# A change to a kernel

A Trainium2 kernel in raw Bass. Each change is traced through the code before it is run; then its result is given, and at the end why.

## The inputs

From the reference program:

~~~python
D_MODEL = 1024
BATCH = 1
SEQ = 512
DEPTH = 2
GRID_W = 64
CTX_LEN = 256
HEAD_DIM = 64
N_HEADS_TOTAL = D_MODEL // HEAD_DIM
A_HEADS = N_HEADS_TOTAL // 2
A_KV_HEADS = A_HEADS // 4
A_REP = A_HEADS // A_KV_HEADS
B_HEADS = N_HEADS_TOTAL // 4
C_HEADS = N_HEADS_TOTAL // 4
DIFF_DIM = HEAD_DIM // 2
WIN_H_MAX = 8
WIN_W = 16
Q_BLOCK = 128
FFN_DIM = ((8 * D_MODEL // 3 + 127) // 128) * 128
ROPE_THETA = 10000.0
EPS = 1e-6
IN_SIZES = (A_HEADS * HEAD_DIM, A_KV_HEADS * HEAD_DIM, A_KV_HEADS * HEAD_DIM,
            B_HEADS * HEAD_DIM, B_HEADS * HEAD_DIM, B_HEADS * HEAD_DIM,
            C_HEADS * HEAD_DIM, C_HEADS * HEAD_DIM, C_HEADS * HEAD_DIM)
IN_COLS = A_HEADS * HEAD_DIM + 2 * A_KV_HEADS * HEAD_DIM + 3 * B_HEADS * HEAD_DIM + 3 * C_HEADS * HEAD_DIM
CHUNK = 64
QBLOCK = 128
MIX_WIDTH = D_MODEL
CONV_WIDTH = MIX_WIDTH // 4
CONV_K = 3
ATT_WIDTH = (MIX_WIDTH - CONV_WIDTH) // 2
DSA_HEADS = ATT_WIDTH // HEAD_DIM
ROPE_DIM = HEAD_DIM // 4
def setup_inputs(seed=0):
    out = dict(first_inputs(seed))
    for name, value in second_inputs(seed + 1).items():
        if name != "x":
            out[name + "_2"] = value
    return out
def setup_inputs(seed=0):
    import zlib
    import numpy as np
    out = dict(_drawn_inputs(seed))
    spreads = {}
    factors = {'b_ada': 3.048,
     'g_norm1': 8.0,
     'gq_a': 8.0,
     'gk_a': 8.0,
     'gq_b': 8.0,
     'gk_b': 8.0,
     'rpb_b': 8.0,
     'gq_c': 8.0,
     'gk_c': 8.0,
     'lambda_q1': 8.0,
     'lambda_k1': 8.0,
     'lambda_q2': 8.0,
     'lambda_k2': 6.825,
     'g_subln': 21.672,
     'g_norm2': 8.0,
     'conv_b': 8.0,
     'rel_bias_2': 3.241}
    for name, (base, spread) in spreads.items():
        noise = np.random.default_rng([zlib.crc32(name.encode()), seed]).standard_normal(out[name].shape)
        drawn = base * np.exp(spread * noise) if base else spread * noise
        out[name] = __import__('jax').numpy.asarray(drawn.astype(out[name].dtype))
    for name, factor in factors.items():
        out[name] = (out[name] * factor).astype(out[name].dtype)
    return out
~~~

## The kernel

This version passes the check below. Parts that the changes do not touch are left out, as marked.

~~~python
import math
from contextlib import ExitStack
import numpy as np
import concourse.bass as bass
from concourse import mybir
F32 = mybir.dt.float32
F32R = mybir.dt.float32r
I32 = mybir.dt.int32
ALU = mybir.AluOpType
ACT = mybir.ActivationFunctionType
AX = mybir.AxisListType
P = 128
D = 1024
KT = D // P
SEQ = 512
CTX = 256
MEM = 256
DEPTH = 2
GRID_W = 64
HEAD = 64
# ... lines 21 to 23 left out
FT = FFN // P
# ... lines 25 to 33 left out
NRAW = 3
NSPLIT = 3
AHEAD = 2
def axial_tables(dim):
# ... lines 38 to 40 left out
    row, col = (t // GRID_W).astype(np.float32), (t % GRID_W).astype(np.float32)
# ... lines 42 to 98 left out
                add(("qkv", s, l), "w_in", l, 0, KT, tile["pieces"])
# ... lines 100 to 142 left out
def qkv_tiles(stream, layer):
    only_kv = stream == "c" and layer == DEPTH - 1
    tiles = []
# ... lines 146 to 157 left out
    for n, c in enumerate((640, 1280, 1408, 2048, 2176)):
        tiles.append(dict(kind="v", col=n * P, pieces=[(0, P, c)]))
    if stream == "c":
# ... lines 161 to 166 stand in the diff
    t += [dict(kind="qk", slot=4 + m, rope=2, scale=1.0, pieces=[(0, P, 1280 + P * m)]) for m in range(2)]
    t.append(dict(kind="qk", slot=6, rope=2, scale=1.0, pieces=[(32 * j, 32, 1536) for j in range(4)]))
    t.append(dict(kind="dv", pieces=[(0, 64, 1216), (64, 64, 1568)]))
    t += [dict(kind="plain", slot=7 + m, scale=0.125, pieces=[(0, P, 1576 + P * m)]) for m in range(3)]
    t += [dict(kind="plain", slot=10 + m, scale=1.0, pieces=[(0, P, 1960 + P * m)]) for m in range(3)]
    t += [dict(kind="v", col=m * P, pieces=[(0, P, 2344 + P * m)]) for m in range(3)]
# ... lines 173 to 178 stand in the diff
SIN_MAX = 3.1415925
def build(nc, A, out, counts):
    ctx = ExitStack()
# ... lines 182 to 186 left out
    def mark(name, key, by=1):
        totals[name] = totals.get(name, 0) + by
        assert (name, key) not in marked, (name, key)
        marked.add((name, key))
        counts[name, key] = totals[name]
        return sems[name], by
    def at(name, key):
        if strict:
            return sems[name], counts[name, key]
        return sems[name], counts.get((name, key), 1)
    marked = set()
    strict = bool(counts)
    with ctx:
        def sb(name, shape, dt=F32, where=ctx):
            return where.enter_context(nc.sbuf_tensor(name, shape, dt))
# ... lines 202 to 205 left out
        RAW = sb("w_raw", [P, NRAW, KT, P])
        WH = sb("w_hi", [P, NSPLIT, KT, P], F32R)
        WL = sb("w_lo", [P, NSPLIT, KT, P], F32R)
        ACC = sb("acc", [P, SEQ])
        RSTD = sb("rstd", [P, SEQ])
        WORK = sb("work", [P, 2304])
        PACK = sb("const_sb", [P, 8 * P + 64 + 2])
        PRM = sb("params", [P, NGRP, P])
# ... lines 214 to 221 stand in the diff
        GSUB = sb("g_sub", [P, 2, HEAD])
        RELC = sb("rel_const", [P, 12])
# ... lines 224 to 231 left out
        PS = ctx.enter_context(nc.psum_tensor("psum", [P, 8, 512], F32))
        IDENT, MEAN, BLK64, BLK32, PAIR, HALF_D, HALF_I, CAUSAL = (PACK[:, i * P:(i + 1) * P] for i in range(8))
# ... lines 234 to 236 left out
        SQ = [WORK[:, 512 * i:512 * i + 512] for i in range(2)]
# ... lines 238 to 245 left out
        ph = ExitStack()
        XN = sb("x_nat", [P, 6, D], where=ph)
# ... lines 248 to 253 stand in the diff
        VN = sb("v_nat", [P, 6, 640], where=ph)
        TB = sb("win_bias", [P, B_HEADS, 14, GRID_W], where=ph)
        ROPE = sb("rope_1", [P, 4, SEQ], where=ph)
        PT = sb("probs_t", [P, 2, 6 * P], where=ph)
        ON = sb("o_nat", [P, 2, D], where=ph)
        ph.close()
        ph = ExitStack()
# ... lines 261 to 265 left out
        ph = ExitStack()
        QK2 = sb("qk_t_2", [P, 19, SEQ], where=ph)
        VN2 = sb("v_nat_2", [P, 4, 384], where=ph)
        DV = sb("dv_nat", [P, 4, P], where=ph)
# ... lines 270 to 277 left out
        ph = ExitStack()
        MQ = sb("mem_q_t", [P, KT, SEQ], where=ph)
        MK = sb("mem_k_t", [P, KT, MEM], where=ph)
        MV = sb("mem_v", [P, 2, D], where=ph)
        MH = sb("mem_hi", [P, KT, MEM], F32R, where=ph)
        ML = sb("mem_lo", [P, KT, MEM], F32R, where=ph)
# ... lines 284 to 286 left out
        ph = ExitStack()
        OUTS = sb("out_nat", [P, 4, D], where=ph)
        ph.close()
        RPB_PAD = nc.dram_tensor("rpb_pad", (120, 64, P), F32).ap()
        REL_PAD = nc.dram_tensor("rel_pad", (12, P, 384), F32).ap()
# ... lines 292 to 298 stand in the diff
                     "probs_turned_b", "pt_copied_a", "pt_copied_b", "pv_done", "o_step", "sub_std", "o_turned_a",
                     "o_turned_b", "o_hi", "o_lo", "resid", "mid_ready", "conv_step", "silu_ready", "prod_ready", "hid_hi",
# ... lines 301 to 303 left out
        block = ctx.enter_context(nc.Block())
        @block.sync
# ... lines 306 to 312 stand in the diff
                    sp.dma_start(RAW[:, c % NRAW, 0:nk, dst:dst + width], w).then_inc(
                        *mark(f"w_loaded{c % NRAW}", key, 16))
# ... lines 315 to 326 stand in the diff
            nk = SEQ + CTX if stream == "x" else CTX
            k0 = 0 if stream == "x" else SEQ
            vt = range(6) if stream == "x" else range(4, 6)
            q0 = 0 if stream == "x" else SEQ
            for t in tiles:
                qc = slice(q0 + t * P, q0 + (t + 1) * P)
                def one(slot_q, slot_k, part, rows):
                    return [(QK[part:part + rows, slot_q, qc], QK[part:part + rows, slot_k, k0:k0 + nk])]
# ... lines 335 to 341 stand in the diff
                    part = 64 * (h % 2)
                    adds = []
                    if stream == "x":
# ... lines 345 to 357 stand in the diff
            return dict(units=units, groups=groups, PT=PT, ON=ON, tiles=8, first=0)
        def attention_units_2(layer):
            units, groups = [], []
            for t in range(4):
                nk = P * (t + 1)
                qc = slice(t * P, (t + 1) * P)
                for h in range(6):
                    part = 64 * (h % 2)
                    units.append(dict(maps=[[(QK2[part:part + 64, 7 + h // 2, qc], QK2[part:part + 64, 10 + h // 2, 0:nk])]],
                                      nk=nk,
# ... lines 368 to 381 stand in the diff
            return dict(units=units, groups=groups, PT=PT2, ON=ON2, tiles=6, first=2)
# ... lines 383 to 411 left out
        def _(pe):
# ... lines 413 to 417 left out
            def product(out_ap, lhs, rhs, nk):
                for k in range(nk):
                    for n, (a, b) in enumerate(((0, 0), (0, 1), (1, 0))):
                        m = pe.matmul(out_ap, lhs(a, k), rhs(b, k), start=(k == 0 and n == 0),
                                      stop=(k == nk - 1 and n == 2))
                return m
            def weights(c):
                w = (WH[:, c % NSPLIT], WL[:, c % NSPLIT])
                pe.wait_ge(*at("w_lo", c))
                return w
            def tile_t(c, out_ap, acts, T, nk=KT):
# ... lines 429 to 440 stand in the diff
                    for half in range(2):
                        b = (2 * i + half) % 8
                        if 2 * i + half >= 8:
                            pe.wait_ge(*at("turned_taken", (S, 2 * i + half - 8)))
                        for k in range(4):
                            m = pe.transpose(PS[:, b, k * P:(k + 1) * P], XN[:, i, (4 * half + k) * P:(4 * half + k + 1) * P],
                                             IDENT)
                        m.then_inc(*mark("turned", (S, 2 * i + half)))
            def stat(S, T, bank=0):
# ... lines 450 to 473 stand in the diff
                            pe.wait_ge(*at("qk_step", (S, j, "norm")))
                        else:
                            pe.wait_ge(*at("raw_copied", (S, j)))
                        prev = [m for m in range(j) if tiles[m]["kind"] == "qk" and tiles[m]["rope"] is not None
# ... lines 478 to 480 left out
                        dst, off = (QK, SEQ if S[1] == "c" else 0) if len(S) > 2 else (QK2, 0)
# ... lines 482 to 488 left out
            def attend(att):
                S, units, groups, PTt, ONt = att["S"], att["units"], att["groups"], att["PT"], att["ON"]
                uses, order = att["uses"], att["order"]
                def bank_free(use, part, sem_u, sem_t):
                    prev = use - 1
                    while prev >= 0:
                        kind, idx = order[prev]
                        if kind == "tile" or part == "a" or units[idx]["nk"] > 512:
                            pe.wait_ge(*(at(sem_t, (S, idx, part)) if kind == "tile" else at(sem_u, (S, idx))))
                            return
                        prev -= 1
                for i in range(len(units) + 4):
# ... lines 501 to 531 left out
                    if 0 <= j < len(units):
                        u = units[j]
                        pe.wait_ge(*at("pt_copied_a", (S, j)))
                        if u["nk"] > 512:
                            pe.wait_ge(*at("pt_copied_b", (S, j)))
# ... lines 537 to 544 stand in the diff
                    j = i - 4
                    if 0 <= j < len(units) and units[j].get("tile_last"):
# ... lines 547 to 550 left out
                        for k in range(att["tiles"]):
# ... lines 552 to 584 left out
            for g in range(NGRP):
                m = pe.transpose(PS[:, 6 + g // 4, (g % 4) * P:(g % 4 + 1) * P], PROWS[:, g, :], IDENT)
            m.then_inc(*mark("turned", "params"))
# ... lines 588 to 598 stand in the diff
                    stat(("n1", s, l), TOKENS[s])
                    stage_end()
                    project(("qkv", s, l), qkv_tiles(s, l), FIRST["qkv", s, l], TOKENS[s], {0: PAIR, 2: PAIR})
# ... lines 602 to 615 left out
            for l in range(DEPTH):
# ... lines 617 to 626 left out
                attend(number_attention(("att2", l), attention_units_2(l)))
                stage_end()
# ... lines 629 to 643 stand in the diff
                attend(number_attention(("att3", l), attention_units_3()))
                stage_end()
                out_proj(("mem_out", l), FIRST["mem_out", l], SEQ)
# ... lines 647 to 657 left out
        def _(act):
# ... lines 659 to 663 left out
            def split(c):
                nk = CHUNKS[c][3]
                act.wait_ge(*at(f"w_loaded{c % NRAW}", c))
                if c >= NSPLIT:
                    act.wait_ge(*at("w_used", c - NSPLIT))
                nc.scalar.activation(WH[:, c % NSPLIT, 0:nk, :], RAW[:, c % NRAW, 0:nk, :], ACT.Copy).then_inc(
                    *mark("w_hi", c))
            def split_ahead(c):
                if c + AHEAD < len(CHUNKS):
                    split(c + AHEAD)
            def rows_in():
                act.wait_ge(*at("zeroed", "rows"))
# ... lines 676 to 681 left out
                for name, (c0, n) in PCOL.items():
# ... lines 683 to 686 left out
                    while a < c0 + n:
                        b = min(c0 + n, (a // P + 1) * P)
                        act.dma_start(PROWS[a % P:a % P + b - a, a // P, :], v[a - c0:b - c0, :]).then_inc(
# ... lines 690 to 702 left out
            def norm(S, src, T, bias):
                for k in range(KT):
                    if k >= 2:
                        act.wait_ge(*at("sum_step", (S, max(k - 2, 1))))
                    nc.scalar.activation(SQ[k % 2][:, 0:T], src[:, k, 0:T], ACT.Square).then_inc(
# ... lines 708 to 716 left out
            def project(S, tiles, c0, T, dst, off):
                n = len(tiles)
                for i in range(n + 1):
                    if i < n:
# ... lines 721 to 735 stand in the diff
                        if j >= 2 and "blk" in tiles[j - 2]:
                            act.wait_ge(*at("qk_step", (S, j - 2, "norm")))
                        nc.scalar.activation(TMP[j % 2][:, 0:T], PS[:, 4 + j % 2, 0:T], ACT.Sqrt,
                                             bias=EPSC[:, 0:1], scale=1.0 / (64, 32)[tiles[j]["blk"]]).then_inc(
# ... lines 740 to 743 left out
            def attend(att):
                S, units, groups, PTt = att["S"], att["units"], att["groups"], att["PT"]
                owner = {s: u for u, unit in enumerate(units) for s in unit["sub"]}
                for i in range(len(units) + 5):
                    if i < len(units):
                        u = units[i]
                        for m, s in enumerate(u["sub"]):
# ... lines 751 to 756 left out
                            nc.scalar.activation(
# ... lines 758 to 760 left out
                                accum_out=SUMS[:, u["group"] % 2, 8 * m + u["head"]:8 * m + u["head"] + 1]).then_inc(
                                    *mark("exp_done", (S, s)))
                    j = i - 1
                    if 0 <= j < len(units):
# ... lines 765 to 769 left out
                        nc.scalar.activation(PTt[:, j % 2, 0:w], PS[:, 4, 0:w], ACT.Copy).then_inc(
                            *mark("pt_copied_a", (S, j)))
                    j = i - 3
                    if 0 <= j < len(units) and units[j]["last"] and groups[units[j]["group"]]["diff"]:
                        g = units[j]["group"]
                        act.wait_ge(*at("o_step", (S, g, "ss")))
                        nc.scalar.activation(SSQ[:, 1, :], SSQ[:, 0, :], ACT.Sqrt, bias=EPSC[:, 0:1],
                                             scale=1.0 / HEAD).then_inc(*mark("sub_std", (S, g)))
# ... lines 778 to 785 left out
            def ffn(S, c0, T, l, groups, parts):
# ... lines 787 to 793 left out
                def silu(q):
# ... lines 795 to 805 left out
                for n, step in enumerate(steps):
# ... lines 807 to 813 left out
                    if parts == 2:
                        i = part * FT + q
                        nc.scalar.activation((MU, MG)[part][:, q % 3, 0:T], PS[:, lin_bank(up), 0:T], ACT.Identity,
                                             bias=prm("conv_b", l * 2 * FT + i),
                                             scale=prm("conv_w", l * 6 * FT + 2 * FT + i)).then_inc(
# ... lines 819 to 836 left out
            def layer_norm(S, mem=None):
                if mem is not None:
                    nc.scalar.activation(MH[:, :, :], CT[:, :, :], ACT.Copy).then_inc(*mark("mem_hi_made", mem))
                for k in range(KT):
# ... lines 841 to 843 left out
                    nc.scalar.activation(SQ[k % 2], XT[:, k, :], ACT.Square).then_inc(*mark("sq_ready", (S, k)))
# ... lines 845 to 848 left out
                for k in range(KT):
                    act.wait_ge(*at("norm_mid", (S, k)))
                    nc.scalar.activation(XT[:, k, :], TMP[k % 2], ACT.Identity,
                                         bias=prm(name + "_b_2", S[1] * KT + k)).then_inc(*mark("x_ready", (S, k)))
                    act.wait_ge(*at("x_ready", (S, k)))
                    nc.scalar.activation(HH[:, k, :], XT[:, k, :], ACT.Copy).then_inc(*mark("h_hi", (S, k)))
# ... lines 855 to 860 left out
            for l in range(DEPTH):
                act.dma_start(GSUB[:, l, :], A["g_subln"][l:l + 1, :].broadcast_to([P, HEAD])).then_inc(
# ... lines 863 to 869 left out
            act.wait_ge(*at("zeroed", "rel"))
            act.dma_start(RPB_PAD, RPBR[:, :].unsqueeze(1).broadcast_to([120, 64, P])).then_inc(
# ... lines 872 to 892 stand in the diff
                    act.dma_start(ROPE[:, i, :], A["const_rope"][:, i, :]).then_inc(
                        *mark("tab_in", ("rope", l) if i == 3 else (l, i), 16))
                for part in range(2):
                    for h in range(B_HEADS):
                        row = (l * B_HEADS + h) * 15 + 1 - part
                        act.dma_start(TB[64 * part:64 * part + 64, h, :, :],
                                      bass.AP(RPB_PAD.tensor, row * 64 * P + 63, [[P - 1, 64], [64 * P, 14], [1, 64]])
                                      ).then_inc(*mark("tab_in", ("win", l) if (part, h) == (1, 3) else (l, part, "w", h), 16))
# ... lines 901 to 903 left out
                    project(("qkv", s, l), qkv_tiles(s, l), FIRST["qkv", s, l], TOKENS[s], QK, SEQ if s == "c" else 0)
# ... lines 905 to 918 left out
            for k in range(KT):
                nc.scalar.activation(HH[:, k, :], XT[:, k, :], ACT.Copy).then_inc(*mark("h_hi", ("x", k)))
            stage_end()
            for l in range(DEPTH):
                act.dma_start(POSI[:, :], A["positions_2"][0:1, :].broadcast_to([P, SEQ])).then_inc(
                    *mark("tab_in", ("pos", l), 16))
                for h in range(6):
                    act.dma_start(TBK[:, h, :], bass.AP(REL_PAD.tensor, (l * 6 + h) * P * 384 + 127, [[383, P], [1, 256]])
                                  ).then_inc(*mark("bias2_in", (l, h), 16))
# ... lines 928 to 932 left out
                for m in range(2):
                    act.wait_ge(*at("cv_step", (l, m, "y")))
                    nc.scalar.activation(HH[:, m, :], TMP[m], ACT.Copy).then_inc(*mark("cv_hi", (l, m)))
                for n, (t, h) in enumerate(INDEX_STEPS):
# ... lines 937 to 939 left out
                    nc.scalar.activation(SQ[n % 2][:, 0:(t + 1) * P], PS[:, n % 2, 0:(t + 1) * P], ACT.Relu).then_inc(
# ... lines 941 to 943 left out
                stage_end()
# ... lines 945 to 952 stand in the diff
                    nc.scalar.activation(MQ[:, n, :], PS[:, lin_bank(n), :], ACT.Copy, scale=1.0 / 16).then_inc(
                        *mark("raw_copied", (("mem_q", l), n)))
# ... lines 955 to 963 left out
            for i in range(8):
                act.wait_ge(*at("out_turned", i))
                nc.scalar.activation(OUTS[:, i // 2, 512 * (i % 2):512 * (i % 2) + 512], PS[:, i, :], ACT.Copy).then_inc(
# ... lines 967 to 973 left out
        def _(dve):
# ... lines 975 to 979 left out
            def own(name, key, ins):
                ins.then_inc(*mark(name, key))
                dve.wait_ge(*at(name, key))
            def lo(name, key, out_ap, full, hi):
                nc.vector.tensor_tensor(out_ap, full, hi.bitcast(F32), ALU.subtract).then_inc(*mark(name, key))
# ... lines 985 to 1000 left out
            def norm(S, src, T, gain, bias):
                add_up(S, lambda k: SQ[k % 2][:, 0:T], lambda k: dve.wait_ge(*at("sq_ready", (S, k))), T)
# ... lines 1003 to 1017 left out
            def project(S, tiles, c0, T, dst, off, tables, v_dst):
                n = len(tiles)
                rotated = []
                for i in range(n + 2):
                    j = i - 1
                    if 0 <= j < n and "blk" in tiles[j]:
# ... lines 1024 to 1026 left out
                        dve.wait_ge(*at("blk_std", (S, j)))
                        own("qk_step", (S, j, "recip"), nc.vector.reciprocal(r, r))
                        dve.wait_ge(*at("raw_copied", (S, j)))
# ... lines 1030 to 1032 left out
                    if 0 <= j < n and tiles[j]["kind"] == "qk" and tiles[j]["rope"] is not None:
# ... lines 1034 to 1040 left out
                        rotated.append(j)
                        nc.vector.tensor_tensor(r, PS[:, 6 + j % 2, 0:T], tables[:, t["rope"] + 1, 0:T], ALU.mult).then_inc(
# ... lines 1043 to 1052 stand in the diff
                    dve.wait_ge(*at("resid", prev))
                if gate is not None:
                    i = nc.vector.scalar_tensor_tensor(x[:, k, 0:T], ps, gate, x[:, k, 0:T], ALU.mult, ALU.add)
# ... lines 1056 to 1061 left out
            def attend(att):
                S, units, groups, PTt, ONt = att["S"], att["units"], att["groups"], att["PT"], att["ON"]
                for i in range(len(units) + 5):
                    if i < len(units):
                        u = units[i]
                        for s in u["sub"]:
                            ps = PS[:, 2 * (s % 2):2 * (s % 2) + 2, :].rearrange("p b c -> p (b c)")
                            dve.wait_ge(*at("scores_done", (S, s)))
                            for n, (a, b, bias) in enumerate(u["adds"]):
                                if bias.shape[1] == 1:
                                    ins = nc.vector.tensor_scalar(ps[:, a:b], ps[:, a:b], bias, None, ALU.add)
                                else:
                                    ins = nc.vector.tensor_tensor(ps[:, a:b], ps[:, a:b], bias, ALU.add)
                                own("bias_step", (S, s, n), ins)
                            nc.vector.tensor_reduce(NMAX[:, s % 4:s % 4 + 1], ps[:, 0:u["nk"]], AX.X, ALU.max,
                                                    negate=True).then_inc(*mark("neg_max", (S, s)))
# ... lines 1078 to 1099 left out
                    if 0 <= j < len(units) and units[j]["last"]:
# ... lines 1101 to 1103 left out
                        nh, dv = gr["heads"], gr["dv"]
# ... lines 1105 to 1118 left out
                    if 0 <= j < len(units) and units[j]["last"] and groups[units[j]["group"]]["diff"]:
# ... lines 1120 to 1122 left out
                        nh, dv = gr["heads"], gr["dv"]
# ... lines 1124 to 1137 left out
            def ffn(S, c0, T, l, groups, parts, x, gate):
                total = sum(n for _, n in groups)
                place = [(g, j) for g, (_, n) in enumerate(groups) for j in range(n)]
                def product(q):
                    if parts == 2:
                        dve.wait_ge(*at("silu_ready", (S, q)))
                        nc.vector.tensor_tensor(MG[:, q % 3, 0:T], MG[:, q % 3, 0:T], MU[:, q % 3, 0:T],
                                                ALU.mult).then_inc(*mark("prod_ready", (S, q)))
                    else:
                        dve.wait_ge(*at("mid_ready", (S, q)))
                        if q >= 3:
                            dve.wait_ge(*at("hid_lo", (S, q - 3)))
                        nc.vector.tensor_tensor(MG[:, q % 3, 0:T], MU[:, q % 3, 0:T], MU[:, q % 3, 0:T],
                                                ALU.mult).then_inc(*mark("prod_ready", (S, q)))
# ... lines 1152 to 1156 left out
                for n, step in enumerate(ffn_steps(groups, parts)):
# ... lines 1158 to 1164 left out
                    if parts == 2:
                        i = l * 6 * FT + part * FT + q
                        m = (MU, MG)[part]
                        ps = PS[:, lin_bank(up), 0:T]
# ... lines 1169 to 1190 left out
            def layer_norm(S, mem=None):
# ... lines 1192 to 1202 left out
                for k in range(KT + 1):
                    if k < KT:
                        if k >= 2:
                            dve.wait_ge(*at("x_ready", (S, k - 2)))
# ... lines 1207 to 1212 left out
            nc.vector.memset(PROWS[:, NGRP - 1, :], 0.0).then_inc(*mark("zeroed", "prows"))
            nc.vector.memset(RPBR[:, :], 0.0).then_inc(*mark("zeroed", "rpb"))
            nc.vector.memset(RELR[:, :], 0.0).then_inc(*mark("zeroed", "rows"))
            nc.vector.memset(EPSC[:, 0:1], EPS).then_inc(*mark("zeroed", "eps"))
            nc.vector.memset(EPSC[:, 1:2], LN_EPS).then_inc(*mark("zeroed", "ln_eps"))
# ... lines 1218 to 1220 left out
            dve.wait_ge(*at("turned", "params"))
# ... lines 1222 to 1225 left out
            dve.wait_ge(*at("turned_taken", "params"))
            dve.wait_ge(*at("param_step", "prm"))
            for i, scale in enumerate((0.125, 1.0, 0.125, 1.0, 32.0 ** -0.5, 1.0)):
                src = prm_range("gains", 0, 12).rearrange("p (l i) -> p l i", i=6)[:, :, i]
                nc.vector.tensor_scalar(HG[:, :, i], src, scale, None, ALU.mult).then_inc(*mark("param_step", ("hg", i)))
# ... lines 1231 to 1233 left out
                own("param_step", ("lam_prod", l), nc.vector.tensor_tensor(prod[:, l], v[:, :, 0, :], v[:, :, 1, :], ALU.mult))
                nc.vector.tensor_reduce(LAM[:, l, 2:4], prod[:, l], AX.X, ALU.add).then_inc(
                    *mark("param_step", "lam_sum" if l else ("lam_sum", l)))
            dve.wait_ge(*at("param_act", "lam_exp"))
            for l in range(DEPTH):
                lam_init = 0.8 - 0.6 * math.exp(-0.3 * l)
                own("param_step", ("lam_diff", l), nc.vector.tensor_tensor(LAM[:, l, 3:4], LAM[:, l, 1:2], LAM[:, l, 0:1],
                                                                          ALU.subtract))
                own("param_step", ("neg_lam", l), nc.vector.tensor_scalar(LAM[:, l, 2:3], LAM[:, l, 3:4], -lam_init, None,
# ... lines 1243 to 1254 stand in the diff
                for w, name in enumerate(("g_norm1", "g_norm2")):
                    for s in range(2):
# ... lines 1257 to 1260 left out
            for l in range(DEPTH):
                for s in ("c", "x"):
# ... lines 1263 to 1266 left out
                    if si:
                        dve.wait_ge(*at("tab_in", ("win", l)))
# ... lines 1269 to 1273 left out
                    project(("qkv", s, l), qkv_tiles(s, l), FIRST["qkv", s, l], TOKENS[s], QK, SEQ if si else 0, ROPE,
                            lambda t: VN[:, t0:t0 + nt, t["col"]:t["col"] + P])
# ... lines 1276 to 1296 left out
            for l in range(DEPTH):
# ... lines 1298 to 1330 left out
                dve.wait_ge(*at("bias2_in", (l, 5)))
# ... lines 1332 to 1357 left out
                stage_end()
# ... lines 1359 to 1372 stand in the diff
                out_proj(("mem_out", l), FIRST["mem_out", l], SEQ, XT, lambda k: None)
                stage_end()
# ... lines 1375 to 1402 left out
~~~

## The check

Each version is built for the chip and then run in the instruction-level simulator with its race detector on. The run must end, and the outputs must be finite and agree with the reference within bounds. A version can fail by a data race, a semaphore race, a deadlock, NaN or inf, wrong values, a read of memory that it has not written, or a refusal by the build. The simulator fills memory that was never written with NaN and refuses most reads of bytes that still belong to an earlier tile. The race detector takes semaphore waits and drains, with what follows from them, as order. Queue order serves between TensorE's matmuls and transposes, except in the row-tile case below; on another engine it does not order a compute instruction's write after an earlier compute instruction's read, whatever the distance. It also counts as data races, when nothing orders them, two engines on one PSUM bank and 32-partition quadrant, reads included; two matmuls from different row tiles of one tiling mode into one bank and quadrant; and two Pool instructions in which different Q7 cores both read or both write the same 16 partitions, the cores being counted from each operand's start partition. A wait on an engine's compute instruction covers its earlier compute instructions. Most reads of SBUF or PSUM bytes last written under another tensor's name are refused, padding included.

## Change 1, to the kernel above

~~~diff
--- before.py
+++ after.py
@@ -161,6 +161,11 @@
         for t in tiles:
             t["rope"] = None
     return tiles
+def is_value(tile):
+    return tile["kind"] in ("v", "dv")
+def aux_before(tiles, j):
+    before = [m for m in range(j) if m % 2 == j % 2 and ("blk" in tiles[m] or is_value(tiles[m]))]
+    return before[-1] if before else None
 def mixer_tiles():
     t = [dict(kind="qk", slot=m, rope=0, scale=0.125, pieces=[(0, P, 768 + P * m)]) for m in range(3)]
     t.append(dict(kind="qk", slot=3, rope=0, scale=1.0, pieces=[(0, 64, 1152), (64, 64, 1152)]))
@@ -173,6 +178,8 @@
     t += [dict(kind="plain", slot=13 + m, scale=1.0, pieces=[(0, P, P * m)]) for m in range(6)]
     return t
 CHUNKS, FIRST = weight_chunks()
+def is_split(c):
+    return CHUNKS[c][0] != "w_ada"
 INDEX_STEPS = [(t, h) for t in range(1, 4) for h in range(8)]
 ROUND = 12582912.0
 TWO_PI_PARTS = (6.28125, float(np.float32(0.00193500518798828125)), 2 * math.pi - 6.28125 - 0.00193500518798828125)
@@ -214,8 +221,6 @@
         MOD = sb("mod", [P, DEPTH, 48, 2])
         GMOD = sb("gain_mod", [P, DEPTH, 2, 2, KT])
         SILU = sb("silu_c", [P, KT, 2])
-        SILUH = sb("silu_hi", [P, KT, 2], F32R)
-        SILUL = sb("silu_lo", [P, KT, 2], F32R)
         HG = sb("head_gain", [P, 2, 6])
         LAMV = sb("lam_vec", [P, 2, 4, 32])
         LAM = sb("lam", [P, 2, 4])
@@ -248,6 +253,9 @@
         PROWS = sb("param_rows", [P, NGRP, P], where=ph)
         RPBR = sb("rpb_rows", [120, P], where=ph)
         RELR = sb("rel_rows", [12, 384], where=ph)
+        ph.close()
+        ph = ExitStack()
+        MROW = sb("mod_rows_sb", [2, 2 * 6 * D], where=ph)
         ph.close()
         ph = ExitStack()
         QK = sb("qk_t", [P, 13, SEQ + CTX], where=ph)
@@ -292,7 +300,7 @@
         for i in range(NRAW):
             sem(f"w_loaded{i}")
         for name in ("w_hi", "w_lo", "w_used", "stage_end", "consts_in", "rows_in", "acts_in", "mem_in", "bias_in",
-                     "tab_in", "bias2_in", "pad_written", "zeroed", "x_ready", "mem_hi_made", "mem_lo_made", "turned", "turned_taken", "param_step", "param_act",
+                     "tab_in", "bias2_in", "pad_written", "zeroed", "x_ready", "mod_rows", "v_turned", "mem_hi_made", "mem_lo_made", "turned", "turned_taken", "param_step", "param_act",
                      "ada_done", "sq_ready", "sum_step", "stat_done", "std_ready", "norm_step", "norm_mid", "h_hi", "h_lo",
                      "lin_done", "raw_copied", "raw_squared", "v_copied", "blk_done", "blk_std", "qk_step",
                      "rot_done", "rope_step", "scores_done", "bias_step", "neg_max", "exp_done", "mix_step", "probs_turned_a",
@@ -306,7 +314,7 @@
         def _(sp):
             for c, (name, layer, k0, nk, pieces) in enumerate(CHUNKS):
                 if c >= NRAW:
-                    sp.wait_ge(*at("w_lo", c - NRAW))
+                    sp.wait_ge(*at("w_lo" if is_split(c - NRAW) else "w_used", c - NRAW))
                 for n, (dst, width, src) in enumerate(pieces):
                     w = A[name][layer, k0 * P:(k0 + nk) * P, src:src + width].rearrange("(k p) n -> p k n", p=P)
                     key = c if n == len(pieces) - 1 else (c, n)
@@ -315,12 +323,17 @@
         @block.gpsimd
         def _(pool):
             for c, (_, _, _, nk, _) in enumerate(CHUNKS):
+                if not is_split(c):
+                    continue
                 pool.wait_ge(*at("w_hi", c))
                 nc.gpsimd.tensor_tensor(WL[:, c % NSPLIT, 0:nk, :], RAW[:, c % NRAW, 0:nk, :],
                                         WH[:, c % NSPLIT, 0:nk, :].bitcast(F32), ALU.subtract).then_inc(
                                             *mark("w_lo", c))
         def lin_bank(i):
             return i % 4
+        def wide(values, col, head):
+            fits = col + P <= values.shape[1] and (head + 2) * HEAD <= 512
+            return values[:, col:col + (P if fits else HEAD)]
         def attention_units_1(stream, layer):
             units, groups = [], []
             tiles = range(4) if stream == "x" else range(2)
@@ -335,7 +348,7 @@
                 for h in range(8):
                     part, slot = 64 * (h // 4), h % 4
                     units.append(dict(maps=[one(slot, 4, part, 64)], nk=nk, adds=[],
-                                      v=[VN[:, j, 64 * (h // 4):64 * (h // 4) + 64] for j in vt],
+                                      v=[wide(VN[:, j, :], 64 * (h // 4), h) for j in vt],
                                       t=t, group=len(groups), head=h, dv=64, last=h == 7))
                 groups.append(dict(heads=8, dv=64, col=0, diff=False))
                 for h in range(4):
@@ -345,13 +358,13 @@
                         bias = TB[:, h, 6 - 2 * t:14 - 2 * t, :].rearrange("p a b -> p (a b)")
                         adds = [(0, SEQ, bias)]
                     units.append(dict(maps=[one(5 + h // 2, 7 + h // 2, part, 64)], nk=nk, adds=adds,
-                                      v=[VN[:, j, P + 64 * h:P + 64 * h + 64] for j in vt],
+                                      v=[wide(VN[:, j, :], P + 64 * h, h) for j in vt],
                                       t=t, group=len(groups), head=h, dv=64, last=h == 3))
                 groups.append(dict(heads=4, dv=64, col=512, diff=False))
                 for h in range(4):
                     part = 64 * (h % 2)
                     units.append(dict(maps=[one(9 + h // 2, 11 + h // 2, part + 32 * m, 32) for m in range(2)],
-                                      nk=nk, adds=[], v=[VN[:, j, 384 + 64 * h:448 + 64 * h] for j in vt],
+                                      nk=nk, adds=[], v=[wide(VN[:, j, :], 384 + 64 * h, h) for j in vt],
                                       t=t, group=len(groups), head=h, dv=64, last=h == 3))
                 groups.append(dict(heads=4, dv=64, col=768, diff=True, layer=layer))
                 units[-1]["tile_last"] = True
@@ -368,14 +381,14 @@
                                       adds=([(0, P, TBK[:, h, P:2 * P])] if t == 0 else
                                             ([(0, nk - 2 * P, RELC[:, layer * 6 + h:layer * 6 + h + 1])] if t > 1 else [])
                                             + [(nk - 2 * P, nk, TBK[:, h, :])]),
-                                      v=[VN2[:, j, 64 * h:64 * h + 64] for j in range(t + 1)],
+                                      v=[wide(VN2[:, j, :], 64 * h, h) for j in range(t + 1)],
                                       t=t, group=len(groups), head=h, dv=64, last=h == 5))
                 groups.append(dict(heads=6, dv=64, col=384, diff=False))
                 for h in range(6):
                     part = 64 * (h % 2)
                     units.append(dict(maps=[[(QK2[part:part + 64, h // 2, qc], QK2[part:part + 64, 3, 0:nk])]],
                                       nk=nk, adds=[(0, nk, DMASK[:, t, 0:nk])],
-                                      v=[DV[:, j, 0:64] for j in range(t + 1)],
+                                      v=[wide(DV[:, j, :], 0, h) for j in range(t + 1)],
                                       t=t, group=len(groups), head=h, dv=64, last=h == 5))
                 groups.append(dict(heads=6, dv=64, col=0, diff=False))
                 units[-1]["tile_last"] = True
@@ -429,12 +442,6 @@
                 w = weights(c)
                 product(out_ap, lambda a, k: w[a][:, k, :], lambda b, k: acts[b][:, k, 0:T], nk).then_inc(
                     *mark("w_used", c))
-            def tile_n(c, bank, acts, T):
-                w = weights(c)
-                for t in range(T // P):
-                    m = product(PS[:, bank, t * P:(t + 1) * P], lambda a, k: acts[a][:, k, t * P:(t + 1) * P],
-                                lambda b, k: w[b][:, k, :], KT)
-                m.then_inc(*mark("w_used", c))
             H = (HH, HL)
             def turn_in(S, n):
                 for i in range(n):
@@ -450,24 +457,31 @@
                 pe.wait_ge(*at("sum_step", (S, "total")))
                 pe.matmul(PS[:, bank, 0:T], MEAN, ACC[:, 0:T], start=True, stop=True).then_inc(
                     *mark("stat_done", S))
+            def aux_bank_free(S, tiles, j):
+                p = aux_before(tiles, j)
+                if p is not None:
+                    pe.wait_ge(*at("v_copied" if is_value(tiles[p]) else "blk_std", (S, p)))
+            def turn_values(S, j, T):
+                for t in range(T // P):
+                    m = pe.transpose(PS[:, 4 + j % 2, t * P:(t + 1) * P], SQ[j % 2][:, t * P:(t + 1) * P], IDENT)
+                m.then_inc(*mark("v_turned", (S, j)))
             def project(S, tiles, c0, T, rots):
                 n = len(tiles)
                 for i in range(n + 2):
                     if i < n:
                         if i >= 4:
-                            kind = tiles[i - 4]["kind"]
-                            pe.wait_ge(*at("v_copied" if kind in ("v", "dv") else "raw_copied", (S, i - 4)))
-                        if tiles[i]["kind"] in ("v", "dv"):
-                            tile_n(c0 + i, lin_bank(i), H, T)
-                        else:
-                            tile_t(c0 + i, PS[:, lin_bank(i), 0:T], H, T)
+                            pe.wait_ge(*at("raw_copied", (S, i - 4)))
+                        tile_t(c0 + i, PS[:, lin_bank(i), 0:T], H, T)
                     j = i - 1
                     if 0 <= j < n and tiles[j]["kind"] == "qk" and "blk" in tiles[j]:
                         pe.wait_ge(*at("raw_squared", (S, j)))
-                        if j >= 2 and "blk" in tiles[j - 2]:
-                            pe.wait_ge(*at("blk_std", (S, j - 2)))
+                        aux_bank_free(S, tiles, j)
                         pe.matmul(PS[:, 4 + j % 2, 0:T], BLK[tiles[j]["blk"]], SQ[j % 2][:, 0:T], start=True,
                                   stop=True).then_inc(*mark("blk_done", (S, j)))
+                    if 0 <= j < n and is_value(tiles[j]):
+                        pe.wait_ge(*at("raw_copied", (S, j)))
+                        aux_bank_free(S, tiles, j)
+                        turn_values(S, j, T)
                     j = i - 2
                     if 0 <= j < n and tiles[j]["kind"] == "qk" and tiles[j]["rope"] is not None:
                         if "blk" in tiles[j]:
@@ -537,8 +551,9 @@
                         g = u["group"]
                         if u["head"] == 0 and g >= 2:
                             pe.wait_ge(*at("o_step", (S, g - 2, "scaled")))
+                        col = u["head"] * u["dv"]
                         for kt, v in enumerate(u["v"]):
-                            m = pe.matmul(PS[:, 6 + g % 2, u["head"] * u["dv"]:(u["head"] + 1) * u["dv"]],
+                            m = pe.matmul(PS[:, 6 + g % 2, col:col + v.shape[1]],
                                           PTt[:, j % 2, kt * P:(kt + 1) * P], v, start=kt == 0,
                                           stop=kt == len(u["v"]) - 1)
                         m.then_inc(*mark("pv_done", (S, j)))
@@ -588,11 +603,22 @@
             pe.wait_ge(*at("acts_in", "last"))
             pe.wait_ge(*at("turned_taken", "params"))
             turn_in("in", 6)
-            pe.wait_ge(*at("param_step", "silu_lo"))
+            pe.wait_ge(*at("param_act", "silu"))
             stage_end()
-            for l in range(DEPTH):
-                for n in range(48):
-                    tile_t(FIRST["ada", l] + n, PS[:, l, 2 * n:2 * n + 2], (SILUH, SILUL), 2)
+            for n in range(2 * 48):
+                c = FIRST["ada", 0] + n
+                if n % 4 == 0 and n >= 32:
+                    pe.wait_ge(*at("mod_rows", n // 4 - 8))
+                pe.wait_ge(*at(f"w_loaded{c % NRAW}", c))
+                for k in range(KT):
+                    m = pe.matmul(PS[0:2, n // 4 % 8, n % 4 * P:(n % 4 + 1) * P], SILU[:, k, :], RAW[:, c % NRAW, k, :],
+                                  start=k == 0, stop=k == KT - 1)
+                m.then_inc(*mark("w_used", c))
+            pe.wait_ge(*at("mod_rows", 23))
+            for n in range(2 * 48):
+                m = pe.transpose(PS[:, n // 48, 2 * (n % 48):2 * (n % 48) + 2], MROW[:, n * P:(n + 1) * P],
+                                 IDENT[0:2, 0:2])
+            m.then_inc(*mark("turned", "mod"))
             stage_end()
             for l in range(DEPTH):
                 for s in ("c", "x"):
@@ -629,15 +655,19 @@
                 out_proj(("mix_out", l), FIRST["mix_out", l], SEQ)
                 stage_end()
                 layer_norm(("ln1", l))
-                for n in range(2 * KT):
+                kv = ("mem_kv", l)
+                for n in range(2 * KT + 1):
                     if n >= 4:
-                        pe.wait_ge(*at("v_copied", (("mem_kv", l), n - 4)))
-                    if n < KT:
-                        tile_t(FIRST["mem_kv", l] + n, PS[:, lin_bank(n), 0:MEM], (MH, ML), MEM)
-                    else:
-                        tile_n(FIRST["mem_kv", l] + n, lin_bank(n), (MH, ML), MEM)
+                        pe.wait_ge(*at("raw_copied", (kv, n - 4)))
+                    if n < 2 * KT:
+                        tile_t(FIRST[kv] + n, PS[:, lin_bank(n), 0:MEM], (MH, ML), MEM)
+                    if n > KT:
+                        pe.wait_ge(*at("raw_copied", (kv, n - 1)))
+                        if n > KT + 2:
+                            pe.wait_ge(*at("v_copied", (kv, n - 3)))
+                        turn_values(kv, n - 1, MEM)
                 for n in range(KT):
-                    pe.wait_ge(*(at("v_copied", (("mem_kv", l), 2 * KT - 4 + n)) if n < 4 else
+                    pe.wait_ge(*(at("raw_copied", (kv, 2 * KT - 4 + n)) if n < 4 else
                                  at("raw_copied", (("mem_q", l), n - 4))))
                     tile_t(FIRST["mem_q", l] + n, PS[:, lin_bank(n), 0:SEQ], H, SEQ)
                 stage_end()
@@ -721,15 +751,17 @@
                         split_ahead(c0 + i)
                         t = tiles[i]
                         ps = PS[:, lin_bank(i), 0:T]
-                        if t["kind"] not in ("v", "dv"):
-                            act.wait_ge(*at("w_used", c0 + i))
-                            if "blk" in t:
-                                if i >= 2 and "blk" in tiles[i - 2]:
-                                    act.wait_ge(*at("blk_done", (S, i - 2)))
-                                nc.scalar.activation(SQ[i % 2][:, 0:T], ps, ACT.Square).then_inc(
-                                    *mark("raw_squared", (S, i)))
-                            nc.scalar.activation(dst[:, t["slot"], off:off + T], ps, ACT.Copy,
-                                                 scale=t.get("scale", 1.0)).then_inc(*mark("raw_copied", (S, i)))
+                        act.wait_ge(*at("w_used", c0 + i))
+                        if "blk" in t or is_value(t):
+                            p = aux_before(tiles, i)
+                            if p is not None:
+                                act.wait_ge(*at("v_turned" if is_value(tiles[p]) else "blk_done", (S, p)))
+                        if "blk" in t:
+                            nc.scalar.activation(SQ[i % 2][:, 0:T], ps, ACT.Square).then_inc(
+                                *mark("raw_squared", (S, i)))
+                        to = SQ[i % 2][:, 0:T] if is_value(t) else dst[:, t["slot"], off:off + T]
+                        nc.scalar.activation(to, ps, ACT.Copy, scale=t.get("scale", 1.0)).then_inc(
+                            *mark("raw_copied", (S, i)))
                     j = i - 1
                     if 0 <= j < n and "blk" in tiles[j]:
                         act.wait_ge(*at("blk_done", (S, j)))
@@ -872,21 +904,16 @@
                 *mark("pad_written", "rpb", 16))
             act.dma_start(REL_PAD, RELR[:, :].unsqueeze(1).broadcast_to([12, P, 384])).then_inc(
                 *mark("pad_written", "last", 16))
-            for c in range(AHEAD):
-                split(c)
             act.wait_ge(*at("turned_taken", "params"))
             c0 = PCOL["c"][0] % P
             silu_in = PRM[:, PCOL["c"][0] // P, c0:c0 + 16].rearrange("p (s k) -> p k s", s=2)
             nc.scalar.activation(SILU[:, :, :], silu_in, ACT.Silu).then_inc(*mark("param_act", "silu"))
-            act.wait_ge(*at("param_act", "silu"))
-            nc.scalar.activation(SILUH[:, :, :], SILU[:, :, :], ACT.Copy).then_inc(*mark("param_act", "silu_hi"))
             act.wait_ge(*at("param_step", "lam_sum"))
             nc.scalar.activation(LAM[:, :, 0:2], LAM[:, :, 2:4], ACT.Exp).then_inc(*mark("param_act", "lam_exp"))
             act.wait_ge(*at("pad_written", "last"))
             stage_end()
-            for l in range(DEPTH):
-                for n in range(48):
-                    split_ahead(FIRST["ada", l] + n)
+            for c in range(AHEAD):
+                split(FIRST["qkv", "c", 0] + c)
             stage_end()
             for l in range(DEPTH):
                 for i in range(4):
@@ -945,8 +972,14 @@
                 out_proj(FIRST["mix_out", l])
                 stage_end()
                 layer_norm(("ln1", l), mem=l)
+                kv = ("mem_kv", l)
                 for n in range(2 * KT):
-                    split_ahead(FIRST["mem_kv", l] + n)
+                    split_ahead(FIRST[kv] + n)
+                    act.wait_ge(*at("w_used", FIRST[kv] + n))
+                    if n >= KT + 2:
+                        act.wait_ge(*at("v_turned", (kv, n - 2)))
+                    nc.scalar.activation(MK[:, n, :] if n < KT else SQ[n % 2][:, 0:MEM], PS[:, lin_bank(n), 0:MEM],
+                                         ACT.Copy).then_inc(*mark("raw_copied", (kv, n)))
                 for n in range(KT):
                     split_ahead(FIRST["mem_q", l] + n)
                     act.wait_ge(*at("w_used", FIRST["mem_q", l] + n))
@@ -1043,10 +1076,11 @@
                             *mark("rope_step", (S, j, "sin")))
                         own("rope_step", (S, j, "cos"), nc.vector.tensor_tensor(q, q, tables[:, t["rope"], 0:T], ALU.mult))
                         nc.vector.tensor_tensor(q, q, r, ALU.add).then_inc(*mark("rope_step", (S, j, "sum")))
-                    if i < n and tiles[i]["kind"] in ("v", "dv"):
-                        dve.wait_ge(*at("w_used", c0 + i))
-                        nc.vector.tensor_copy(v_dst(tiles[i]), PS[:, lin_bank(i), 0:T].rearrange("p (t c) -> p t c", c=P)
-                                              ).then_inc(*mark("v_copied", (S, i)))
+                    j = i - 1
+                    if 0 <= j < n and is_value(tiles[j]):
+                        dve.wait_ge(*at("v_turned", (S, j)))
+                        nc.vector.tensor_copy(v_dst(tiles[j]), PS[:, 4 + j % 2, 0:T].rearrange("p (t c) -> p t c", c=P)
+                                              ).then_inc(*mark("v_copied", (S, j)))
             def residual(S, n, c, ps, k, T, x, gate, scale, prev=None):
                 dve.wait_ge(*at("w_used", c))
                 if prev is not None:
@@ -1243,12 +1277,13 @@
                                                                          ALU.add))
                 nc.vector.tensor_scalar(GSUB[:, l, :], GSUB[:, l, :], 1.0 - lam_init, None, ALU.mult).then_inc(
                     *mark("param_step", ("g_sub", l)))
-            dve.wait_ge(*at("param_act", "silu_hi"))
-            lo("param_step", "silu_lo", SILUL[:, :, :], SILU[:, :, :], SILUH[:, :, :])
             turn_in("in", 6, lambda i: (XT, i) if i < 4 else (CT, i - 4))
             stage_end()
+            for b in range(24):
+                dve.wait_ge(*at("w_used", FIRST["ada", 0] + 4 * b + 3))
+                nc.vector.tensor_copy(MROW[:, b * 512:(b + 1) * 512], PS[0:2, b % 8, :]).then_inc(*mark("mod_rows", b))
+            dve.wait_ge(*at("turned", "mod"))
             for l in range(DEPTH):
-                dve.wait_ge(*at("w_used", FIRST["ada", l] + 47))
                 own("param_step", ("mod", l), nc.vector.tensor_tensor(
                     MOD[:, l, :, :], PS[:, l, 0:96].rearrange("p (n s) -> p n s", s=2),
                     prm_range("b_ada", l * 48, 48).unsqueeze(2).broadcast_to([P, 48, 2]), ALU.add))
@@ -1359,14 +1394,11 @@
                 out_proj(("mix_out", l), FIRST["mix_out", l], SEQ, XT, lambda k: None)
                 stage_end()
                 layer_norm(("ln1", l), mem=l)
-                for n in range(2 * KT):
-                    dve.wait_ge(*at("w_used", FIRST["mem_kv", l] + n))
-                    if n < KT:
-                        ins = nc.vector.tensor_copy(MK[:, n, :], PS[:, lin_bank(n), 0:MEM])
-                    else:
-                        ins = nc.vector.tensor_copy(MV[:, :, (n - KT) * P:(n - KT + 1) * P],
-                                                    PS[:, lin_bank(n), 0:MEM].rearrange("p (t c) -> p t c", c=P))
-                    ins.then_inc(*mark("v_copied", (("mem_kv", l), n)))
+                for n in range(KT, 2 * KT):
+                    dve.wait_ge(*at("v_turned", (("mem_kv", l), n)))
+                    nc.vector.tensor_copy(MV[:, :, (n - KT) * P:(n - KT + 1) * P],
+                                          PS[:, 4 + n % 2, 0:MEM].rearrange("p (t c) -> p t c", c=P)).then_inc(
+                                              *mark("v_copied", (("mem_kv", l), n)))
                 stage_end()
                 attend(number_attention(("att3", l), attention_units_3()))
                 stage_end()
~~~

### Trace

1. Inventory of the hunks.
 - `is_value`, `aux_before`, `is_split`: pure Python selectors.
 - SILUH and SILUL go; `MROW` [2, 12288] F32 joins the overlay.
 - Semaphores `mod_rows` and `v_turned` are added.
 - SP waits `w_used` instead of `w_lo` for ada chunks; Pool skips them.
 - `wide` gives P@V a 128-column operand; units 1 and 2 use it.
 - PE: `tile_n` goes. Values are projected transposed, staged in SQ, turned into banks 4/5. Ada runs in fp32 from RAW into partitions 0:2, then 96 transposes. mem_kv is reworked.
 - ACT: value copies to SQ, MK copies, first split moved to the qkv chunks.
 - DVE: `v_copied` reads banks 4/5; MROW copies; MV only.

2. Overlay. MROW takes 12288*4 = 49152 B per partition. The QK phase that follows takes 39936+15360+14336+8192+6144+8192 = 92160 B, so MROW does not raise the peak. Its bytes previously held XN, PROWS, RPBR and RELR. PE turns XN before its `stage_end`, and ACT waits `pad_written` "last" before its own; that count includes the rpb DMA. MROW's first write follows DVE's `stage_end`. The ROPE and TB DMAs follow ACT's second `stage_end`. Closed.

3. Weight ring in ada. For c=0..95 PE waits `w_loaded{c%3}` and marks `w_used`; SP loads c after `w_used` c-3. At c=96, 97, 98 `is_split(c-3)` is false, so SP waits `w_used` 93, 94, 95; at 99 it waits `w_lo` 96. Does anything still ask for `w_lo` of an ada chunk? `weights` is no longer called there, and Pool skips exactly the same set. ACT's `split(96)` waits `w_used` 93, which PE marks. The name test relies on the string "w_ada", whose `add` line is left out. The contiguous ada order follows from the old `range(AHEAD)` and `split_ahead(FIRST["ada", l] + n)`.

4. Could ACT splitting 96 and 97 hang? It needs loads released by `w_used` 93 and 94. PE in that stage waits only on loads and `mod_rows`, never on ACT. No cycle.

5. Ada product. lhsT SILU[:, k, :] is [128, 2], rhs RAW is [128, 128], both F32; output is PS[0:2, n//4%8, 128 columns]. n=0..3 fills bank 0; each group finishes before the next `start` clears bits, so data stays. n=32 returns to bank 0 and waits `mod_rows` 0; n=92 uses bank 7 and waits `mod_rows` 15. DVE copies batch b after `w_used` 4b+3, when all four groups are complete. SILU is covered by `param_act` "silu". `turn_in` used the banks earlier, before the barrier.

6. Turning the rows. After `mod_rows` 23 every MROW column is written. Transpose n takes [2, 128] with IDENT[0:2, 0:2] into PS[:, n//48, 2*(n%48)] as [128, 2]. n=47 ends at column 96 of bank 0; n=48 starts bank 1. This is the layout `MOD` reads, with s on the pair, as SILU's "p k s" gives. DVE waits `turned` "mod". Banks 0 and 1 were last read for batches 16 and 17, both covered by 23. All transposes start at row 0, so there is one row tile.

7. `project`, SQ reuse. ACT on value i waits `v_turned` or `blk_done` of the nearest earlier same-parity user, then copies into SQ[i%2]. In the mixer the values are tiles 7, 14, 15, 16. Tile 16 waits `v_turned` 14, which PE marks in iteration 15. Tile 7 has no SQ predecessor if the mixer has no `blk`, as its printed tiles show. Could DVE's left-out table scratch collide with it? Those lines cannot be read. A later Relu write to SQ is preceded by ACT's wait for `w_used` of tile 22, which covers PE's turn of 16.

8. Banks 4/5. PE waits `blk_std` or `v_copied` of the same predecessor: 15 waits for 7, 16 for 14. Does this form a loop? PE iteration i needs `raw_copied` i-1, which ACT gives after `w_used` i-1 and `v_turned` no later than i-3; DVE's needed `v_copied` is also no later than i-3. PE's own loop runs to n+1, so the last value is turned. No cycle. Linear banks are now read only by ACT, and `raw_copied` i-4 covers its Square too.

9. Lost waits in `project`. PE used to wait `v_copied` in the linear loop; now its last DVE wait in the mixer is `v_copied` 14. Rope ends at tile 6, before that in DVE's program, so roped QK2 stays ordered. Tiles 15 and 16 write VN2, read by `attend`; the printed ACT stream has `stage_end` after the index steps.

10. mem_kv. PE n=9 turns tile 8 after `raw_copied` 8; n=11 turns 10 after `v_copied` 8; n=16 turns 15 after `v_copied` 13. ACT n=10 waits `v_turned` 8 before rewriting SQ[0]; its copy of 8 follows `norm_mid` of the last k, later than DVE's layer-norm reads of SQ. Banks 4/5 are first written after `raw_copied` 8, hence after those normalising steps as well.

11. mem_q reads HL, which `lo` on DVE writes. mem_q's old first wait was `v_copied` 12; the new first wait is ACT's `raw_copied` 12. Is HL then unordered? PE already passed `v_copied` 13 at n=16, and a wait on an engine's compute instruction covers its earlier compute instructions, including layer_norm's `lo`. That closes it. MK and MV are read after `stage_end`.

12. `wide`. Head 0 writes columns 0..127, and head 1's `start` overwrites 64..191. Per the Trainium skill's PSUM page, `first_mm` clears bits over the bank but not data, so head 0's finished columns survive. Head 7 gives (9)*64 = 576 > 512 and falls to 64. VN at 576 and VN2 at 320 fall to 64 by width; DV head 5 ends at 448. Source columns lie in fully written tiles: VN has five P-wide tiles, and DV's copy is P wide. The spill after a last head is not part of the result.

13. Weighing. No certain failure appears; the remaining risk is in left-out lines, such as table scratch and index-stage banks. The riskiest new access is mem_q's read of HL, closed by `pe.wait_ge(*at("v_copied", (kv, n - 3)))`. The forecast is a pass.

Verdict before the run: it passes the check (chance of passing: 84 in 100).

### Result

The version passed the check.

## Why change 1 passed

A near version failed with a data race:

~~~text
PsumBankConflict: PSUM bank conflict (core 0): PE WRITE(psum) and the earlier DVE READ(psum) both use PSUM bank 5, partitions 0-31, and nothing orders them: the earlier instruction is DVE instruction #1581 and engine PE is only synchronized with DVE instructions through #1572.
Prior Instruction I-32309 : DVE TensorCopy wait:S[v_turned]>=21 out=[dt.float32@dv_nat_set:[[512, 128], [1, 512]]] in=[dt.float32@psum_set+2560:[[4096, 128], [1, 512]]]  update:S[v_copied]++1
[cut]
~~~

From that version to this one:

~~~diff
--- before.py
+++ after.py
@@ -164,4 +164,7 @@
 def is_value(tile):
     return tile["kind"] in ("v", "dv")
+def aux_before(tiles, j):
+    before = [m for m in range(j) if m % 2 == j % 2 and ("blk" in tiles[m] or is_value(tiles[m]))]
+    return before[-1] if before else None
 def mixer_tiles():
     t = [dict(kind="qk", slot=m, rope=0, scale=0.125, pieces=[(0, P, 768 + P * m)]) for m in range(3)]
@@ -456,8 +459,7 @@
                     *mark("stat_done", S))
             def aux_bank_free(S, tiles, j):
-                if j >= 2 and "blk" in tiles[j - 2]:
-                    pe.wait_ge(*at("blk_std", (S, j - 2)))
-                if j >= 2 and is_value(tiles[j - 2]):
-                    pe.wait_ge(*at("v_copied", (S, j - 2)))
+                p = aux_before(tiles, j)
+                if p is not None:
+                    pe.wait_ge(*at("v_copied" if is_value(tiles[p]) else "blk_std", (S, p)))
             def turn_values(S, j, T):
                 for t in range(T // P):
@@ -752,8 +754,7 @@
                         act.wait_ge(*at("w_used", c0 + i))
                         if "blk" in t or is_value(t):
-                            if i >= 2 and "blk" in tiles[i - 2]:
-                                act.wait_ge(*at("blk_done", (S, i - 2)))
-                            if i >= 2 and is_value(tiles[i - 2]):
-                                act.wait_ge(*at("v_turned", (S, i - 2)))
+                            p = aux_before(tiles, i)
+                            if p is not None:
+                                act.wait_ge(*at("v_turned" if is_value(tiles[p]) else "blk_done", (S, p)))
                         if "blk" in t:
                             nc.scalar.activation(SQ[i % 2][:, 0:T], ps, ACT.Square).then_inc(
~~~

The easiest place to break is the reuse of auxiliary banks 4 and 5 in `project`. Value tile j is turned into `PS[:, 4 + j % 2, ...]`, and DVE empties that bank under `v_copied`. In `mixer_tiles`, the `dv` tile is 7 and the `v` tiles are 14, 15 and 16. Bank 5's user before tile 15 is therefore tile 7, eight back.

The near version looked only at `tiles[j - 2]`. For tile 15 that is tile 13, a `plain` tile, so PE took no wait.

Its message fits. The DVE copy goes to `dv_nat` from offset 2560, and 2560/512 is bank 5. `v_turned>=21` follows the 20 marks of the four qkv projections (five `v` tiles each), so the copy is tile 7 of the first layer's mixer. The PE side of the pair is cut; it is likely tile 15's turn.

Here `aux_before(tiles, 15)` returns 7, and `pe.wait_ge(*at("v_copied" if is_value(tiles[p]) else "blk_std", (S, p)))` orders the turn after that copy. Tile 14 has no predecessor, and tile 16 waits for 14.

The deciding rule, two engines on one PSUM bank and quadrant, reads included, is in the message, and the PSUM skill page states it too.

On a chip. No chip run of this version is shown, and a pass in the simulator leaves that open.

The trace in hindsight. Step 8 decided it: "15 waits for 7, 16 for 14" names the wait that the near version lacked, that of 15 for 7 (for tile 16 it already waited on tile 14), although step 13 named another access as the riskiest. Step 3 leaned on the left-out `add` line for the name "w_ada". Step 7 left open DVE's table scratch, whose lines are not printed; the passing run reports no conflict from either in the simulator.

To carry over. When values start to share alternating PSUM banks with other tiles, list the tiles that really use each bank and check that each new write waits for the reader of the nearest earlier user, not for tile j - 2.
